# A change to a kernel

A Trainium2 kernel in raw Bass. Each change is traced through the code before it is run; then its result is given, and at the end why.

## The inputs

From the reference program:

~~~python
D_MODEL = 1024
BATCH = 1
SEQ = 512
DEPTH = 2
NSA_HEADS = 8
NSA_GROUPS = 2
NSA_HPG = NSA_HEADS // NSA_GROUPS
NSA_DK = 64
NSA_DV = 64
CMP_BLOCK = 32
CMP_STRIDE = 16
SLC_BLOCK = 64
N_SELECT = 16
WINDOW = 512
MLA_HEADS = 8
MLA_NOPE = 64
MLA_ROPE = 32
MLA_V = 64
MLA_Q_RANK = 384
MLA_KV_RANK = 256
ROPE_THETA = 10000.0
D_FF = 2816
N_MOD = 9
Q_BLOCK = 128
NORM_EPS = 1e-6
IN_SPLITS = (
    NSA_HEADS * NSA_DK,
    NSA_GROUPS * NSA_DK,
    NSA_GROUPS * NSA_DV,
    NSA_GROUPS * NSA_DK,
    NSA_GROUPS * NSA_DV,
    NSA_GROUPS * NSA_DK,
    NSA_GROUPS * NSA_DV,
    3 * NSA_HEADS,
    MLA_Q_RANK,
    MLA_KV_RANK,
    MLA_ROPE,
    2 * D_MODEL,
)
IN_TOTAL = sum(IN_SPLITS)
DEPTH_2 = 1
N_BRANCH = 4
BRANCH_WIDTH = 512
ML_HEADS = 4
ML_DK = 128
ML_DV = 128
FX_HEADS = 4
FX_DH = 128
LRU_WIDTH = 512
LRU_BLOCKS = 8
LRU_BLOCK = 64
CONV_WIDTH = 4
LRU_C = 8.0
GLA_HEADS = 4
GLA_DK = 64
GLA_DV = 128
GLA_RANK = 16
GLA_TAU = 16.0
D_FF_2 = 4 * D_MODEL
CHUNK = 64
def setup_inputs(seed=0):
    out = dict(first_inputs(seed))
    for name, value in second_inputs(seed + 1).items():
        if name != "x":
            out[name + "_2"] = value
    return out
def setup_inputs(seed=0):
    import zlib
    import numpy as np
    out = dict(_drawn_inputs(seed))
    spreads = {}
    factors = {'mla_q_norm': 8.0, 'mla_kv_norm': 3.878, 'fx_qnorm_g_2': 2.933, 'fx_knorm_g_2': 2.751}
    for name, (base, spread) in spreads.items():
        noise = np.random.default_rng([zlib.crc32(name.encode()), seed]).standard_normal(out[name].shape)
        drawn = base * np.exp(spread * noise) if base else spread * noise
        out[name] = __import__('jax').numpy.asarray(drawn.astype(out[name].dtype))
    for name, factor in factors.items():
        out[name] = (out[name] * factor).astype(out[name].dtype)
    return out
~~~

## The kernel

This version passes the check below. Parts that the changes do not touch are left out, as marked.

~~~python
S = 512
DM = 1024
FF1 = 22
FF2 = 32
NRAW = 5
NW = 3
AHEAD = 2
CHUNK_FF = 11
MIX_ADA = 10
def chunks(n, step):
    return [(a, min(step, n - a)) for a in range(0, n, step)]
def plan():
# ... lines 13 to 21 left out
    def ffn(g, u, d, nf, ahead=False):
        for a, n in chunks(nf, CHUNK_FF):
            for j in range(a, a + n):
                if ahead and j < 4:
                    continue
# ... lines 27 to 123 left out
def columns():
    at, n = {}, 0
    for name, w in ([(f"{x}{l}", w) for l in range(2) for x, w in
                       (("bada", 72), ("qn", 3), ("kvn", 2), ("pek", 32), ("pev", 32))]
                    + [("fin", 8), ("n1", 8), ("n2", 8), ("bml", 13), ("bfx", 8), ("blru", 8), ("bgla", 8), ("bg", 32),
# ... lines 129 to 137 left out
    def up(self, *keys, frees=None):
        self.n += 1
        for k in keys + ((("free", frees),) if frees else ()):
            if self.counted:
                assert self.at[k] >= self.n, k
            else:
                self.at[k] = self.n
        return self.sem, 1
# ... lines 146 to 148 left out
    def now(self):
        return self.sem, self.n
# ... lines 151 to 155 left out
    def wait_ge(self, sem, n):
        if self.seen.get(sem.name, 0) < n:
            self.seen[sem.name] = n
            if self.eng is not None:
                self.eng.wait_ge(sem, n)
# ... lines 161 to 202 left out
def program(nc, A, OUT):
# ... lines 204 to 207 left out
    MUL, ADD, SUB, MAX, MIN = ALU.mult, ALU.add, ALU.subtract, ALU.max, ALU.min
    todo = plan()
    cols, ncol = columns()
    slot, before, split = {}, {}, [i for i, t in enumerate(todo) if t[5]]
# ... lines 212 to 228 left out
    acc = sb(top, "acc", [128, 512])
    tmp = [sb(top, f"tmp{i}", [128, 512]) for i in range(4)]
# ... lines 231 to 239 left out
    with ExitStack() as c:
# ... lines 241 to 243 left out
        with ExitStack() as c1:
# ... lines 245 to 256 left out
            with ExitStack() as c2:
# ... lines 258 to 260 left out
                mT = [sb(c2, f"mT{i}", [128, 512]) for i in range(3)] + [acc]
# ... lines 262 to 347 left out
    def sem(name):
        return top.enter_context(nc.semaphore(name))
# ... lines 350 to 354 left out
    s_pe, s_act, s_dve, s_pool = (Signal(sem(n)) for n in ("pe_done", "act_done", "dve_done", "pool_done"))
# ... lines 356 to 382 left out
    def tensor_engine(pe, TE):
# ... lines 384 to 463 left out
        def square_sums(st, o):
            pe.wait_ge(*s_pool["sq", st])
            quarter_sums(o, 0, acc, True, False)
            pe.wait_ge(*s_act["tail", st, 1])
            ins = quarter_sums(o, 0, tmp[1], False, True)
            if st == "s":
                pe.wait_ge(*s_pool["sq fin"])
                quarter_sums(o, 1, more, True, False)
                pe.wait_ge(*s_act["tail fin", 1])
# ... lines 473 to 528 left out
        def ffn(st, last=None, first=False):
# ... lines 530 to 549 left out
            for a0, n in chunks(nf, CHUNK_FF):
                for jj in range(a0, a0 + n):
                    if first and jj < 4:
                        continue
# ... lines 554 to 576 left out
        def mix(l):
# ... lines 578 to 621 left out
            def latent_sums(k0):
                if k0 == 3:
                    o = take(("q2", st))
                    pe.wait_ge(*s_pool["cq", st, 2])
                    quarter_sums(o, 0, acc)
# ... lines 627 to 629 left out
                if k0 == 6:
                    by_token(("ms2", st), acc, 2, s_act["sums", st])
# ... lines 632 to 640 left out
            for h in range(8):
                fm(("uq", st, h), f"uq{l}", 3, h, qh, ql, ("cq", st))
                if h == 2:
                    row(("rk", st), acc)
# ... lines 645 to 740 left out
        def head_norm(br, sq, c):
            fill(c, 4)
            o = take(("hq", br))
            for h in range(4):
                pe.wait_ge(*s_pool["hsq", br, h])
                ins = quarter_sums(o, h, sq(h))
            ins.then_inc(*s_pe.up(("ps", ("hq", br))))
            fill(c, 1)
            by_token(("hs", br), sq(0), 4, s_act["sums", br])
# ... lines 750 to 940 left out
            s_pe.mark(("end", "s"))
            ring[:] = [list(range(8)), 0]
        pe.wait_ge(*IDENT)
        o = take(("ms", "f10", 0))
        for k in range(4):
            pe.wait_ge(*s_dve["sq0 pair", k])
            ins = sums(o, 4 * k, uf(2 * k + 1))
        ins.then_inc(*s_pe.up(("ps", ("ms", "f10", 0))))
        spare = take(("spare", "f10"))
        keep_warm(spare, 1)
        row(("r", "f10"), tmp[3], True)
        keep_warm(spare, 2)
        for l in range(2):
            ffn(f"f1{l}", ("d", "f20", FF1 - CHUNK_FF, 7), l == 0)
            mix(l)
            ffn(f"f2{l}", ("wo", f"m{l}", 7))
        second()
        ffn("up", ("wo", "s", 7))
    def scalar_engine(act, SC):
        tiles = Tiles(todo)
        rounded = [0]
        def get(name, k0, c0, ahead=AHEAD):
            i = tiles.get(name, k0, c0)
            while rounded[0] <= min(i + ahead, len(todo) - 1):
                t = rounded[0]
                rounded[0] += 1
                if todo[t][5]:
                    n = todo[t][2] * todo[t][4]
                    act.wait_ge(*landed(t))
                    if before[t] is not None:
                        act.wait_ge(*s_pe["w", before[t]])
                    SC.activation(wh[slot[t]][:, 0:n], raw[t % NRAW][:, 0:n], ACT.Copy).then_inc(*s_hi.up(("hi", t)))
            return i
        def side(st):
            if tiles.side:
                n, g, k = tiles.side.pop(0)
                if st == "f20" and 8 * g + k == MIX_ADA:
                    act.wait_ge(*table("crow f20"))
                    SC.activation(crow[:], crow[:], ACT.Silu).then_inc(*s_act.up(("crow", st)))
                get(n, 8 * g + k, 0)
        def fm(name, nk, c, k0=0, st=None):
            for a, n in chunks(nk, 8):
                get(name, k0 + a, c * 128)
                side(st)
        def tm(name, nk, per):
            for k0, n in chunks(nk, per):
                get(name, k0, 0)
        def copy(g, dst, src, key, scale=1.0):
            act.wait_ge(*s_pe["ps", g])
            SC.activation(dst, src, ACT.Copy, scale=scale).then_inc(*s_act.up(key, frees=g))
        def apply(st, n, dst, shift=None, before_k=None):
            for k in range(n):
                if before_k:
                    before_k(k)
                act.wait_ge(*s_dve["ap", st, k])
                if shift is None:
                    SC.activation(dst[:, k, :], tmp[k % 4][:], ACT.Copy).then_inc(*s_act.up(("uh", st, k)))
                else:
                    SC.activation(dst[:, k, :], tmp[k % 4][:], ACT.Identity, bias=shift(k), scale=1.0).then_inc(*s_act.up(("uh", st, k)))
        def square(st, m, dst):
            act.wait_ge(*s_pool["sq", st, 5])
            for i in range(2):
                act.wait_ge(*s_dve["x", st, m, i])
                w = slice(256 * i, 256 * i + 256)
# ... lines 1005 to 1010 stand in the diff
        def first_two(st, names, row_copy):
            (n0, c0), (n1, c1) = names
            get(n0, 0, c0 * 128)
            if st == "s":
                act.wait_ge(*s_dve["fin mean"])
                SC.activation(lE[1][:, sl(0)], lE[1][:, sl(0)], ACT.Sqrt).then_inc(*s_act.up(("root", st)))
                SC.activation(lE[1][:, sl(1)], lE[1][:, sl(1)], ACT.Sqrt).then_inc(*s_act.up(("root", "final")))
            else:
                act.wait_ge(*s_pe["ps", ("ms", st)])
                SC.activation(tmp[2][:, sl(0)], bank(("ms", st))[:, 0:128], ACT.Sqrt, bias=small[:, 94:95], scale=1.0 / DM).then_inc(
                    *s_act.up(("root", st), frees=("ms", st)))
            act.wait_ge(*s_pe["ps", ("r", st)])
            SC.activation(fours(row_copy), row_of(st), ACT.Copy).then_inc(*s_act.up(("row", st), *row_freed(st)))
            if st in MOD:
                act.wait_ge(*s_pe["ps", ("shift", st)])
                SC.activation(tmp[3][0:32, 256:512], bank(("shift", st))[0:32, 0:256], ACT.Copy).then_inc(*s_act.up(("shift copied", st)))
            get(n1, 0, c1 * 128)
        def normed(st):
            for k in range(8):
                act.wait_ge(*s_dve["ap", st, k])
                act.wait_ge(*s_pe["first two", st, k])
                if st in MOD:
                    SC.activation(uh[:, k, :], tmp[k % 4][:], ACT.Identity, bias=mod[:, MOD[st] + k:MOD[st] + k + 1], scale=1.0).then_inc(*s_act.up(("uh", st, k)))
                else:
                    SC.activation(uh[:, k, :], tmp[k % 4][:], ACT.Copy).then_inc(*s_act.up(("uh", st, k)))
        def spread(st, dg, wait=None, at=32):
            act.wait_ge(*(wait or s_dve["rstd", st]))
            SC.activation(dg[:, 256:512].rearrange("p (b n) -> p b n", n=128), small[:, at + 2:at + 4].unsqueeze(2).broadcast_to([128, 2, 128]),
                          ACT.Copy).then_inc(*s_act.up(("spread", ("r", st), 1)))
        def ffn(st, after, first=False):
            _, g, u, d, nf = stages[st]
            tiles.side = list(ADA.get(st, []))
            for a0, n in chunks(nf, CHUNK_FF):
                for j in range(n):
                    jj = a0 + j
                    s = tmp[jj % 4]
                    if jj == 1 and u and not first:
                        get(g, 0, 128)
                    elif jj > (0 if u else 1) and not (first and jj < 4):
                        fm(g, 8, jj, 0, st)
                    if not u:
                        act.wait_ge(*s_dve["relu", st, jj])
                        SC.activation(s[:], s[:], ACT.Square).then_inc(*s_act.up(("square", st, jj)))
                        if a0:
                            act.wait_ge(*s_pe["ps", ("d", st, a0 - CHUNK_FF, 7)])
                        act.wait_ge(*s_act["square", st, jj])
                        SC.activation(fh[:, j, :], s[:], ACT.Copy).then_inc(*s_act.up(("hh", st, jj)))
                        continue
                    if jj or first:
                        act.wait_ge(*s_pe["ps", ("g", st, jj)])
                        if jj > 3:
                            act.wait_ge(*s_dve["h", st, jj - 4])
                        SC.activation(s[:], bank(("g", st, jj))[:], ACT.Silu).then_inc(*s_act.up(("gate", st, jj), frees=("g", st, jj)))
                    else:
                        act.wait_ge(*s_dve["scaled", st])
                        SC.activation(s[:], s[:], ACT.Silu, bias=small[:, 80:81]).then_inc(*s_act.up(("gate", st, jj)))
                    if jj == 1 and not first:
                        get(u, 0, 128)
                    elif jj and not (first and jj < 4):
                        fm(u, 8, jj, 0, st)
                    act.wait_ge(*s_dve["prod", st, jj])
                    if a0:
                        act.wait_ge(*s_pe["ps", ("d", st, a0 - CHUNK_FF, 7)])
                    SC.activation(fh[:, j, :], s[:], ACT.Copy).then_inc(*s_act.up(("hh", st, jj)))
                for m in range(8):
                    fm(d, n, m, a0, st)
                    if m == 5 and a0 + n == nf and after:
                        root_ready()
                    if a0 + n == nf and st == "f21":
                        act.wait_ge(*s_dve["x", after, m])
                        if m == 0:
                            SC.activation(more[:], x[:, 0, :], ACT.Square, scale=col("fin")).then_inc(*s_act.up(("fin", 0)))
                        elif m < 7:
                            if m > 2:
                                act.wait_ge(*s_pool["fin", m - 2])
# ... lines 1086 to 1091 stand in the diff
                act.wait_ge(*s_pool["fin", 5])
                for i in range(2):
                    w = slice(256 * i, 256 * i + 256)
                    SC.activation(tmp[3][:, w], x[:, 7, w], ACT.Square, scale=col("fin", 7)).then_inc(*s_act.up(("tail fin", i)))
            while tiles.side:
                side(st)
            s_act.mark(("end", st))
            if after:
                raw_high(after, 7)
            act.wait_ge(*s_pe["end", st])
            act.wait_ge(*s_dve["end", st])
            act.wait_ge(*s_pool["end", st])
        def exps(st, n, u, P, F):
            p = P[n % 4]
            L = 128 * u + 128
            act.wait_ge(*s_dve["s", (st, n)])
            SC.activation(p[:, 0:L], p[:, 0:L], ACT.Exp, bias=few(F, n, 0), scale=-1.0, accum_out=few(F, n, 1)).then_inc(*s_act.up(("e", (st, n))))
        def turned(st, n, u, T):
            L = 128 * u + 128
            act.wait_ge(*s_pe["ps", ("T", (st, n))])
            if n > 2:
                act.wait_ge(*s_pe["pv", (st, n - 3)])
            SC.activation(T[n % 3][:, 0:L], bank(("T", (st, n)))[:, 0:L], ACT.Copy).then_inc(*s_act.up(("pt", (st, n)), frees=("T", (st, n))))
        def mix(l):
            st = f"m{l}"
            for i in range(4):
                if i > 1:
                    fm(f"inA{l}", 8, i)
                    copy(("q", st, i), oA[:, i, :], bank(("q", st, i))[:], ("q", st, i), -0.125)
                else:
                    act.wait_ge(*s_dve["scaled", st, i])
                    SC.activation(oA[:, i, :], oA[:, i, :], ACT.Identity, bias=small[:, 80 + i:81 + i], scale=-0.125).then_inc(*s_act.up(("q", st, i)))
            tiles.side = list(ADA.get(st, []))
            fm(f"inA{l}", 8, 4, 0, st)
            fm(f"inA{l}", 8, 5, 0, st)
            for i in range(2):
                fm(f"inA{l}", 8, 6 + i, 0, st)
                copy(("kk", st, i), kk[:, i, :], bank(("kk", st, i))[:], ("kk", st))
            for j16 in range(2):
                for n in "kv":
                    get(f"c1{n}{l}", 0, j16 * 1024)
            act.wait_ge(*s_pool["z1", st])
            for g in range(2):
                act.wait_ge(*s_pe["ps", ("c1", st, g)])
                for i in range(2):
                    SC.activation(hv[32 * i:32 * i + 31, 64 * g:64 * g + 64], bank(("c1", st, g))[32 * i:32 * i + 31, 0:64], ACT.Gelu_apprx_tanh).then_inc(
                        *s_act.up(("hv", st), frees=("c1", st, g)))
            def down(i):
                fm(f"inB{l}", 8, i, 0, st)
                copy(("dn", st, i), cq[:, i, :] if i < 3 else ckv[:, i - 3, :], bank(("dn", st, i))[:], ("dn", st, i))
            down(0)
            down(1)
            get(f"c2{l}", 0, 0)
            down(2)
            act.wait_ge(*s_dve["pc", st])
            SC.activation(v31(pc), v31(pc), ACT.Exp, scale=-1.0).then_inc(*s_act.up(("pc", st)))
            down(3)
            down(4)
            for k0 in (0, 3, 6):
                get(f"inT{l}", k0, 0)
                if k0 == 0:
                    copy(("q2", st), acc[:, 0:256], bank(("q2", st))[:, 0:256], ("sums", st))
            for b in range(4):
                act.wait_ge(*s_pe["ps", (("inT", st), b)])
# ... lines 1156 to 1161 left out
            for h in range(8):
                fm(f"uq{l}", 3, h)
                if h == 4:
                    apply(("ckv", st), 2, ch)
                for h2 in {4: (1,), 5: (2, 3), 6: (4, 5), 7: (6, 7)}.get(h, ()):
                    act.wait_ge(*s_dve["mk0", st])
                    SC.activation(mk[64:128, h2, :], mk[64:128, 0, :], ACT.Copy).then_inc(*s_act.up(("mkr", st)))
            for i in range(4):
                fm(f"uk{l}", 2, i)
                copy(("uk", st, i), mk[0:64, 2 * i, :], bank(("uk", st, i))[0:64, :], ("mk", st))
            tm(f"uv{l}", 2, 2)
            for b in range(4):
                copy((("uv", st), b), mv[:, b, :], bank((("uv", st), b))[:], ("mv", st))
            act.wait_ge(*s_pe["latent", st])
            def gate(n):
                m, x_ = n // 2, "AB"[n % 2]
                act.wait_ge(*s_pe["ps", ("g" + x_, st, m)])
                SC.activation((sA if n % 2 == 0 else sB)[:, m, :], bank(("g" + x_, st, m))[:], ACT.Tanh, scale=0.5).then_inc(
                    *s_act.up(("g" + x_, st, m), frees=("g" + x_, st, m)))
            def round_exps(r, half):
                for n, kind, h, i, br, g in tiles_of(r)[2 * half:2 * half + 2]:
                    p, L = mP[n % 8], 128 * i + 128
                    act.wait_ge(*s_dve["s", (st, n)])
                    SC.activation(p[:, 0:L], p[:, 0:L], ACT.Exp, bias=two(n, 0), scale=-1.0, accum_out=two(n, 1)).then_inc(*s_act.up(("e", (st, n))))
            def round_turned(r, half):
                for n, kind, h, i, br, g in tiles_of(r)[2 * half:2 * half + 2]:
                    L = 128 * i + 128
                    act.wait_ge(*s_pe["ps", ("T", (st, n))])
                    if n > 3:
                        act.wait_ge(*s_pe["pv", (st, n - 4)])
                    SC.activation(mT[n % 4][:, 0:L], bank(("T", (st, n)))[:, 0:L], ACT.Copy).then_inc(*s_act.up(("pt", (st, n)), frees=("T", (st, n))))
            for r in range(len(rounds) + 2):
                if r >= 2:
                    kind, h, parts = rounds[r - 2]
                    if parts[1] == ((3, 0) if kind == "mla" else (3, 1)):
                        copy(("o", st, kind, h), (oA if kind == "nsa" else oB)[:, h, :], bank(("o", st, kind, h))[:], ("o", st, kind, h))
                if r >= 1:
                    for n, quarter in sum(slots[r - 1], []):
                        if quarter == 3:
                            gate(n)
                for half in range(2):
                    if 1 <= r <= len(rounds):
                        round_turned(r - 1, half)
                    if r < len(rounds):
                        round_exps(r, half)
                for n, quarter in sum(slots[r], []):
                    if quarter == 0:
                        get(f"g{'AB'[n % 2]}{l}", 0, 128 * (n // 2))
            s_act.mark(("attend", st))
            act.wait_ge(*s_pe["attend", st])
            act.wait_ge(*s_dve["attend", st])
            for kind, o, h in (("mla", oB, oBh), ("nsa", oA, oAh)):
                for k in range(4):
                    act.wait_ge(*s_act["o", st, kind, k])
                    SC.activation(h[:, k, :], o[:, k, :], ACT.Copy).then_inc(*s_act.up(("oh", st, kind, k)))
            gate(15)
            for m in range(8):
                fm(f"wb{l}", 4, m)
                fm(f"wa{l}", 4, m)
                act.wait_ge(*s_dve["ysum", st, m])
                SC.activation(yh[:, m, :], sA[:, m, :], ACT.Copy, scale=0.5).then_inc(*s_act.up(("yh", st, m)))
            for m in range(8):
                fm(f"wo{l}", 8, m)
                if m == 5:
# ... lines 1226 to 1231 stand in the diff
            act.wait_ge(*s_pe["end", st])
            act.wait_ge(*s_dve["end", st])
            act.wait_ge(*s_pool["end", st])
        def feature(g, name, i, dst, bias, key, func=ACT.Identity, scale=1.0):
            fm(name, 8, i)
            act.wait_ge(*s_pe["ps", g])
            SC.activation(dst, bank(g)[:], func, bias=bias, scale=scale).then_inc(*s_act.up(key, frees=g))
        def log_sigmoid(t, src, wait, key):
            act.wait_ge(*wait)
            SC.activation(t, src, ACT.Abs).then_inc(*s_act.up((key, "abs")))
            act.wait_ge(*s_act.now())
            SC.activation(t, t, ACT.Exp, scale=-1.0).then_inc(*s_act.up((key, "exp")))
            act.wait_ge(*s_act.now())
            SC.activation(t, t, ACT.Ln, bias=1.0).then_inc(*s_act.up((key, "ln")))
        def settle(c):
            for m in c.settled():
                g = ("zg", c.n, m)
                act.wait_ge(*s_pe["ps", g])
                if c.n:
                    act.wait_ge(*s_dve["merged", c.n - 1, m])
                i = 8 * c.n + m
                SC.activation(sg[:, m, :], bank(g)[:], ACT.Tanh, bias=bgh[:, i:i + 1], scale=0.5).then_inc(*s_act.up(g, frees=g))
        def step(c, n):
            for _ in range(n):
                if c.m < 8:
                    m, k = c.step()
                    if k == 0:
                        get("zg", 0, 128 * (8 * c.n + m))
        def fill(c, n=1):
            for _ in range(n):
                settle(c)
                step(c, 1)
        def tokens(name):
            tm(name, 8, 2)
        def head_norm(br, hs, sq, c):
            settle(c)
            step(c, 4)
            settle(c)
            copy(("hq", br), sq(0), bank(("hq", br))[:], ("sums", br))
            step(c, 4)
            step(c, -c.k % 4)
            settle(c)
            for h in range(4):
                act.wait_ge(*s_dve["hn", br, h])
                SC.activation(bh[:, h, :], hs[:, h, :], ACT.Copy).then_inc(*s_act.up(("yh", br, h)))
                if h == 1:
                    step(c, 4)
        def merge(n, c):
            settle(c)
            while c.m < 8:
                step(c, 4)
                settle(c)
            for m in range(8):
                fm(f"br{n}", 4, m)
                if n == 3:
                    act.wait_ge(*s_dve["merged", 3, m])
                    SC.activation(muh[:, m, :], merged[:, m, :], ACT.Copy, scale=0.5).then_inc(*s_act.up(("muh", m)))
        def barrier(sec):
            s_act.mark(("end", sec))
            act.wait_ge(*s_pe["end", sec])
            act.wait_ge(*s_dve["end", sec])
            act.wait_ge(*s_pool["end", sec])
        def final(k):
            act.wait_ge(*s_dve["u", "s", 7])
            SC.activation(x[:, k, :], x[:, k, :], ACT.Identity, bias=0.0, scale=col("fin", k)).then_inc(*s_act.up(("fx", k)))
        def second():
# ... lines 1298 to 1308 left out
            copy(("r1",), acc[:], bank(("r1",))[:], "rowcopy")
# ... lines 1310 to 1400 left out
                feature(("lr", i), "zlru", i, rR[:, i % 2, :], col("blru", i), ("xb", i))
            for i in range(4):
                feature(("lr", 4 + i), "zlru", 4 + i, rgy[:, i, :], col("blru", 4 + i), ("rgy", i), ACT.Gelu_apprx_tanh)
            c = Clock(2)
            for i in range(4):
                act.wait_ge(*s_pe["ps", ("ga", i)])
                act.wait_ge(*s_dve["rhb"])
                act.wait_ge(*s_dve["rxc", 3])
                SC.activation(rR[:, i, :], bank(("ga", i))[:], ACT.Tanh, bias=rhb[:, i:i + 1], scale=0.5).then_inc(*s_act.up(("rR", i), frees=("ga", i)))
                act.wait_ge(*s_pe["ps", ("gx", i)])
                SC.activation(rI[:, i, :], bank(("gx", i))[:], ACT.Tanh, bias=rhb[:, 4 + i:5 + i], scale=0.5).then_inc(*s_act.up(("rI", i), frees=("gx", i)))
                fill(c)
                act.wait_ge(*s_dve["rlog", i])
                SC.activation(rT[:, i, :], rR[:, i, :], ACT.Tanh, scale=-1.0).then_inc(*s_act.up(("rT", i)))
                SC.activation(rR[:, i, :], rR[:, i, :], ACT.Exp).then_inc(*s_act.up(("ra", i)))
                fill(c)
            fill(c, 4)
            for i in range(4):
                act.wait_ge(*s_dve["rT", i])
                SC.activation(rT[:, i, :], rT[:, i, :], ACT.Sqrt, scale=0.25).then_inc(*s_act.up(("rs", i)))
            for i in range(4):
                act.wait_ge(*s_dve["ry", i])
                SC.activation(bh[:, i, :], rxc[:, i, :], ACT.Copy).then_inc(*s_act.up(("yh", 2, i)))
                fill(c, 3)
            barrier("lr")
            merge(2, c)
            get("gwa", 0, 0)
            for j in range(2):
                act.wait_ge(*s_pe["ps", ("la", j)])
                SC.activation(ggg[:, 1 + j, :], bank(("la", j))[:], ACT.Identity, bias=col("gba", j)).then_inc(*s_act.up(("la", j), frees=("la", j)))
                log_sigmoid(gE[:, j, :], ggg[:, 1 + j, :], s_act["la", j], ("gls", j))
            for i in range(4):
                feature(("gl", i), "zgla", i, gqk[:, i, :], col("bgla", i), ("gqk", i))
            for i in range(2):
                bc, kd = ghs[:, i, :], ghs[:, 2 + i, :]
                act.wait_ge(*s_dve["bc", i])
                SC.activation(gdec[:, i, :].unsqueeze(2), b64(bc)[:, :, 63:64], ACT.Exp).then_inc(*s_act.up(("gdec", i)))
                act.wait_ge(*s_dve["kd raw", i])
                SC.activation(kd, kd, ACT.Exp).then_inc(*s_act.up(("kd", i)))
                SC.activation(gE[:, i, :], bc, ACT.Exp).then_inc(*s_act.up(("gE", i)))
                act.wait_ge(*s_dve["gq", i])
                SC.activation(gE[:, i, :], bc, ACT.Exp, scale=-1.0).then_inc(*s_act.up(("gEn", i)))
            for i in range(4):
                feature(("gl", 4 + i), "zgla", 4 + i, tmp[i][:], col("bgla", 4 + i), ("gs", i))
                act.wait_ge(*s_act.now())
                SC.activation(ggg[:, i, :], tmp[i][:], ACT.Tanh, scale=0.5).then_inc(*s_act.up(("gg", i)))
            tokens("zglaT")
            c = Clock(3)
            for i in range(2):
                act.wait_ge(*s_dve["gk", i])
                copy(("kT", i), gE[:, i, :], bank(("kT", i))[:], ("kdT", i))
            fill(c, 7)
            for h in range(4):
                copy(("go", h), ghs[:, h, :], bank(("go", h))[:], ("ghs", h))
                if h == 1:
                    fill(c, 2)
            head_norm(3, ghs, squared_gla, c)
            barrier("gl")
            merge(3, c)
            act.wait_ge(*s_pe["before merge", 3])
            for m in range(8):
                fm("wo2", 8, m)
                if m == 5:
                    root_ready()
# ... lines 1465 to 1470 stand in the diff
        for k in range(0, 8, 2):
            act.wait_ge(*s_x_at(k))
            SC.activation(uf(k), x[:, k, :], ACT.Square).then_inc(*s_act.up(("sq0", k)))
        act.wait_ge(*table("crow f10"))
        SC.activation(crow[:], crow[:], ACT.Silu).then_inc(*s_act.up(("crow", "f10")))
        spread("f10", tmp[3], s_pool["rstd", "f10"])
        q0 = MOD["f10"]
        def rest(k):
            if k == 1:
                act.wait_ge(*s_dve["ap", "f10", 0])
                copy(("r", "f10"), more[:], bank(("r", "f10"))[:], ("row", "f10"))
            for g in (1, 0):
                get("ada0", 8 * g + k, 0, 0)
            get("gu10", k, 0, 0 if k < 7 else AHEAD)
            act.wait_ge(*s_dve["mod", 0, 1, k])
            act.wait_ge(*s_dve["mod", 0, 0, k])
        apply("f10", 8, uh, lambda k: mod[:, q0 + k:q0 + k + 1], rest)
        for l in range(2):
            if l:
                first_two("f11", (("g11", 0), ("u11", 0)), acc[:])
                normed("f11")
            ffn(f"f1{l}", f"m{l}", l == 0)
            first_two(f"m{l}", ((f"inA{l}", 0), (f"inA{l}", 1)), acc[:])
            normed(f"m{l}")
            mix(l)
            first_two(f"f2{l}", ((f"g2{l}", 0), (f"u2{l}", 0)), acc[:])
            normed(f"f2{l}")
            ffn(f"f2{l}", "f11" if l == 0 else "s")
        first_two("s", (("zml", 0), ("zml", 1)), lE[0][:])
        normed("s")
        second()
        first_two("up", (("up2", 0), ("up2", 1)), acc[:])
        ffn("up", None)
    def vector_engine(dve, V):
        tiles = Tiles(todo)
        rest = [0]
        def get(name, k0, c0, ahead=AHEAD):
            i = tiles.get(name, k0, c0)
            while rest[0] <= min(i + ahead, len(todo) - 1):
                t = rest[0]
                rest[0] += 1
                if todo[t][5]:
                    n, w = todo[t][2] * todo[t][4], slot[t]
                    dve.wait_ge(*s_hi["hi", t])
                    V.tensor_tensor(wl[w][:, 0:n], raw[t % NRAW][:, 0:n], wh[w][:, 0:n].bitcast(F32), SUB).then_inc(*s_lo.up(("lo", t)))
            return i
        def ada(st, l, g, k, ahead=AHEAD):
            i = get(f"ada{l}", 8 * g + k, 0, ahead)
            o = 72 * l + 8 * g + k
            v, op = (1.0, ADD) if g % 3 == 1 else (0.5, MUL) if g in (2, 8) else (0.0, ADD)
            dve.wait_ge(*landed(i))
            dve.wait_ge(*s_act["crow", "f20" if st == "f20" else "f10"])
            V.tensor_tensor_reduce(raw[i % NRAW][:], raw[i % NRAW][:], crow[:], 1.0, 0.0, MUL, ADD, mod[:, o:o + 1]).then_inc(*s_dve.up(("raw", i)))
            dve.wait_ge(*s_dve.now())
            dve.wait_ge(*CONST)
            V.tensor_scalar(mod[:, o:o + 1], mod[:, o:o + 1], col(f"bada{l}", 8 * g + k), v, ADD, op).then_inc(*s_dve.up(("mod", l, g, k)))
        def side(st):
            if tiles.side:
                n, g, k = tiles.side.pop(0)
                ada(st, int(n[3:]), g, k)
        def fm(name, nk, c, k0=0, st=None):
            for a, n in chunks(nk, 8):
                get(name, k0 + a, c * 128)
                side(st)
# ... lines 1535 to 1559 left out
        def first_two(st, names, row_copy):
            (n0, c0), (n1, c1) = names
            get(n0, 0, c0 * 128)
            if st == "s":
# ... lines 1564 to 1567 left out
                V.tensor_scalar(ra, rb, 1e-6, None, MUL).then_inc(*s_dve.up(("mean", "fin")))
                dve.wait_ge(*s_dve["mean", "fin"])
                V.scalar_tensor_tensor(ra, bank(("ms", "s"))[:, 128:256], 1.0 / DM, ra, MUL, ADD).then_inc(*s_dve.up("fin mean", frees=("ms", "s")))
# ... lines 1571 to 1594 left out
        def apply(st, key, src, n, g, dst_h, dst_l, scale, shift=None, before_k=None, after_k=None):
# ... lines 1596 to 1601 left out
            for k in range(n + 1):
# ... lines 1603 to 1613 left out
                elif after_k:
                    continue
# ... lines 1616 to 1626 left out
        def ffn(st, after, first=False):
            _, g, u, d, nf = stages[st]
            tiles.side = list(ADA.get(st, []))
            for a0, n in chunks(nf, CHUNK_FF):
                for j in range(n):
# ... lines 1632 to 1637 left out
                    if u and jj == 0 and not first:
                        for x_, t in (("g", tmp[0]), ("u", tmp[1])):
                            dve.wait_ge(*s_pe["ps", (x_, st, 0)])
                            dve.wait_ge(*s_act["row", st])
                            V.tensor_tensor(t[:], bank((x_, st, 0))[:], acc[:], MUL).then_inc(
# ... lines 1643 to 1654 left out
                    else:
                        dve.wait_ge(*s_pe["ps", ("g", st, jj)])
                        dve.wait_ge(*s_act["row", st])
                        V.scalar_tensor_tensor(s[:], bank(("g", st, jj))[:], 0.0, acc[:], MAX, MUL).then_inc(
                            *s_dve.up(("relu", st, jj), frees=("g", st, jj)))
                    low(fl[:, j, :], s[:], fh[:, j, :], s_act["hh", st, jj], ("h", st, jj))
                for m in range(8):
                    fm(d, n, m, a0, st)
                    gate = mod[:, MOD[st] + 16 + m:MOD[st] + 17 + m] if st in MOD else None
                    update(("d", st, a0, m), m, gate, ("x", after if a0 + n == nf else (st, a0), m))
                    if a0 + n == nf and after:
                        if m == 2 and after in MOD:
                            shift_columns(after)
                        if 0 < m < 7:
                            raw_low(after, m - 1)
# ... lines 1670 to 1672 left out
            if after:
                raw_low(after, 6)
                raw_low(after, 7)
# ... lines 1676 to 1683 left out
            V.tensor_tensor_reduce(P[n % 4][:, 0:L], bank(("S", (st, n)))[:, 0:L], bias, 1.0, 3.0e38, ADD, MIN, few(F, n, 0)).then_inc(
                *s_dve.up(("s", (st, n)), frees=("S", (st, n))))
# ... lines 1686 to 1698 left out
        def mix(l):
            st = f"m{l}"
            for i in range(2):
                dve.wait_ge(*s_pe["ps", ("q", st, i)])
                dve.wait_ge(*s_act["row", st])
                V.tensor_tensor(oA[:, i, :], bank(("q", st, i))[:], acc[:], MUL).then_inc(*s_dve.up(("scaled", st, i), frees=("q", st, i)))
# ... lines 1705 to 1777 left out
            spread(("rk", st), acc, 36)
# ... lines 1779 to 1815 left out
                        V.tensor_tensor_reduce(mP[n % 8][:, 0:L], bank(("S", (st, n)))[:, 0:L], bias, 1.0, 3.0e38, ADD, MIN, two(n, 0)).then_inc(
                            *s_dve.up(("s", (st, n)), *([("slope used", st, h)] if kind == "nsa" else []), frees=("S", (st, n))))
# ... lines 1818 to 1851 left out
            for m in range(8):
                fm(f"wo{l}", 8, m)
                update(("wo", st, m), m, mod[:, MOD[st] + 16 + m:MOD[st] + 17 + m], ("x", f"f2{l}", m))
                if m == 2:
                    shift_columns(f"f2{l}")
                if 0 < m < 7:
                    raw_low(f"f2{l}", m - 1)
            s_dve.mark(("end", st))
            raw_low(f"f2{l}", 6)
            raw_low(f"f2{l}", 7)
# ... lines 1862 to 2131 left out
                                           bank(("ds", i, n % 2))[:, sl(n // 2)], MUL, ADD).then_inc(
                        *s_dve.up(("gst", i), frees=("ds", i, n % 2)))
                fill(c)
            for h in range(4):
                g = ("gS", h)
                dve.wait_ge(*s_pe["ps", g])
                dve.wait_ge(*table("cmask"))
                V.tensor_tensor(tmp[h][:], bank(g)[:], gmask[:], MUL).then_inc(*s_dve.up(("gA", h), frees=g))
                if h % 2:
                    fill(c, 2)
            fill(c, 2)
            head_norm(3, ghs, lambda h: small[:, 72 + h:73 + h], ggg, c)
            barrier("gl")
            merge(3, c)
            for m in range(8):
                fm("wo2", 8, m)
                dve.wait_ge(*s_pool["fx", m])
                update(("wo", "s", m), m, None, ("x", "up", m))
                if m:
                    raw_low("up", m - 1)
            raw_low("up", 7)
            barrier("s")
        V.memset(small[:, 95:96], 0.0).then_inc(*s_dve.up("first"))
        V.memset(small[:, 94:95], 1e-6).then_inc(*s_dve.up("eps"))
        for k in range(1, 8, 2):
            dve.wait_ge(*s_x_at(k))
            V.tensor_tensor(uf(k), x[:, k, :], x[:, k, :], MUL).then_inc(*s_dve.up(("sq0", k)))
            dve.wait_ge(*s_dve.now())
            dve.wait_ge(*s_act["sq0", k - 1])
            V.tensor_tensor(uf(k), uf(k), uf(k - 1), ADD).then_inc(*s_dve.up(("sq0 pair", k // 2)))
        dve.wait_ge(*s_pe["ps", ("ms", "f10", 0)])
        V.reduce_sum(small[:, 0:4], bank(("ms", "f10", 0))[:, 0:16].rearrange("p (k b) -> p b k", b=4), AX.X).then_inc(
            *s_dve.up(("sum", "f10"), frees=("ms", "f10", 0)))
        dve.wait_ge(*s_dve.now())
        V.tensor_scalar(small[:, 0:4], small[:, 0:4], 1.0 / DM, 1e-6, MUL, ADD).then_inc(*s_dve.up(("mean", "f10")))
        ada("f10", 0, 1, 0, 0)
        dve.wait_ge(*s_pool["rstd", "f10"])
        spread(("r", "f10"), tmp[3], 32, range(1))
        def later(k):
            if k:
                ada("f10", 0, 1, k, 0)
            ada("f10", 0, 0, k, 0)
        def split(k):
            get("gu10", k, 0, 0 if k < 7 else AHEAD)
        q0 = MOD["f10"]
        apply("f10", ("u", "f10"), x, 8, ("r", "f10"), uh, ul, lambda k: mod[:, q0 + 8 + k:q0 + 9 + k], lambda k: mod[:, q0 + k:q0 + k + 1], later, split)
        for l in range(2):
            if l:
                first_two("f11", (("g11", 0), ("u11", 0)), acc[:])
            else:
                V.tensor_tensor(small[:, 64:72], col("fin", 0, 8), col("n1", 0, 8), MUL).then_inc(*s_dve.up("fn"))
            ffn(f"f1{l}", f"m{l}", l == 0)
            first_two(f"m{l}", ((f"inA{l}", 0), (f"inA{l}", 1)), acc[:])
            mix(l)
            first_two(f"f2{l}", ((f"g2{l}", 0), (f"u2{l}", 0)), acc[:])
            ffn(f"f2{l}", "f11" if l == 0 else "s")
        first_two("s", (("zml", 0), ("zml", 1)), lE[0][:])
        second()
        first_two("up", (("up2", 0), ("up2", 1)), acc[:])
        ffn("up", None)
    def pool_engine(pool, PO):
        def rstd(key, wait, at, n):
            pool.wait_ge(*wait)
            half = col("half", 0, 4)
            for j in range(n // 4):
# ... lines 2197 to 2211 stand in the diff
        def barrier(sec):
            s_pool.mark(("end", sec))
            pool.wait_ge(*s_pe["end", sec])
            pool.wait_ge(*s_act["end", sec])
            pool.wait_ge(*s_dve["end", sec])
        def mix(l):
            st = f"m{l}"
            pool.wait_ge(*s_dve["u", st, 7])
            PO.memset(kc[:], 0.0).then_inc(*s_pool.up(("z1", st)))
            PO.memset(vc[:], 0.0).then_inc(*s_pool.up(("z1", st)))
            PO.memset(hrep, 0.0).then_inc(*s_pool.up(("z1", st)))
            PO.memset(hv, 0.0).then_inc(*s_pool.up(("z1", st)))
            PO.memset(pc, 0.0).then_inc(*s_pool.up(("zp", st)))
            for i in range(3):
                pool.wait_ge(*s_act["dn", st, i])
                if i == 0:
                    PO.tensor_tensor(acc[:], cq[:, 0, :], cq[:, 0, :], MUL).then_inc(*s_pool.up(("cq", st, 0)))
                    continue
                t = tmp[i % 2]
                PO.tensor_tensor(t[:], cq[:, i, :], cq[:, i, :], MUL).then_inc(*s_pool.up(("cq1", st, i)))
                pool.wait_ge(*s_pool.now())
                PO.tensor_tensor(acc[:], acc[:], t[:], ADD).then_inc(*s_pool.up(("cq", st, i)))
            for i, t in ((3, acc2), (4, tmp[3][:])):
                pool.wait_ge(*s_act["dn", st, i])
                PO.tensor_tensor(t, ckv[:, i - 3, :], ckv[:, i - 3, :], MUL).then_inc(*s_pool.up(("ckv", st, i)))
            rstd(("cq", st), s_dve["mean q", st], 0, 4)
            rstd(("ckv", st), s_dve["mean2", st], 4, 4)
            p5v = p5.rearrange("p (i g h n) -> p i g h n", i=4, g=2, n=32)
            pool.wait_ge(*s_dve["pc", st, "scaled"])
            for g in range(2):
                for i in range(4):
                    PO.tensor_copy(p5v[:, i, g, :, :], pc.rearrange("p (i h g n) -> p i h g n", i=4, h=4, g=2)[:, i, :, g, :]).then_inc(*s_pool.up(("p5", st)))
            pool.wait_ge(*table(f"dist {st}"))
            pool.wait_ge(*s_pe["latent", st])
            pool.wait_ge(*s_dve["mk0", st])
            pool.wait_ge(*s_pool.now())
            for h in range(4):
                for g in range(2):
                    if h > 1:
                        pool.wait_ge(*s_dve["slope used", st, h - 2])
                    PO.tensor_scalar(slope[2 * (h % 2) + g][:], dist[:], -SLOPE[4 * g + h], None, MUL).then_inc(*s_pool.up(("slope", st, h, g)))
            squares(f"f2{l}")
            barrier(st)
        def head_norm(br, hs, sq, wait):
            for h in range(4):
                pool.wait_ge(*wait(h))
                PO.tensor_tensor(sq(h), hs[:, h, :], hs[:, h, :], MUL).then_inc(*s_pool.up(("hsq", br, h)))
            rstd(("h", br), s_dve["mean", "h", br], 0, 16)
        def second():
            pool.wait_ge(*s_act["rowcopy"])
            for k in range(8):
                pool.wait_ge(*s_act["fx", k])
                PO.tensor_tensor(x[:, k, :], x[:, k, :], acc[:], MUL).then_inc(*s_pool.up(("fx", k)))
            for h in range(4):
                for j in range(4):
                    pool.wait_ge(*s_act["lE", h, j])
                    PO.affine_select(out=lE[j][:, 0:128], in_=lE[j][:, 0:128], compare_op=ALU.is_ge, fill=0.0, base=0, pattern=[[1, 128]],
                                     channel_multiplier=-1).then_inc(*s_pool.up(("lE", h, j)))
            head_norm(0, lqk, squared_ml, lambda h: s_dve["hv", h])
            barrier("ml")
            for i in range(8):
                pool.wait_ge(*s_act["xqk", i])
                PO.tensor_tensor(xsq[:, i, :], xqk[:, i, :], xqk[:, i, :], MUL).then_inc(*s_pool.up(("xsq", i)))
            rstd("x", s_dve["mean", "x", 1], 0, 32)
            barrier("fx")
            barrier("lr")
# ... lines 2278 to 2283 left out
        for l in range(2):
# ... lines 2285 to 2288 left out
            barrier(f"f2{l}")
        second()
        s_pool.mark(("end", "up"))
    def sync_engine(sp, SY):
# ... lines 2293 to 2306 left out
        def after(*sections):
# ... lines 2308 to 2317 left out
        for l in range(2):
# ... lines 2319 to 2322 left out
            after(f"f1{l}")
# ... lines 2324 to 2330 left out
            if l == 0:
                upto("g20")
                after("m0")
                tab("crow f20", crow[:], A["crow"])
        for n, j, name, t in (("ml", 0, "zmlT", 1), ("fx", 1, "zfxT", 0), ("gl", 2, "zglaT", 0)):
# ... lines 2336 to 2344 left out
            if n == "gl":
                after("lr")
# ... lines 2347 to 2400 left out
def arrange(x):
# ... lines 2402 to 2482 left out
    put("fin", down(x["final_norm"]))
# ... lines 2484 to 2513 left out
~~~

## The check

Each version is built for the chip and then run in the instruction-level simulator with its race detector on. The run must end, and the outputs must be finite and agree with the reference within bounds. A version can fail by a data race, a semaphore race, a deadlock, NaN or inf, wrong values, a read of memory that it has not written, or a refusal by the build. The simulator fills memory that was never written with NaN and refuses most reads of bytes that still belong to an earlier tile. The race detector takes semaphore waits and drains, with what follows from them, as order. Queue order serves between TensorE's matmuls and transposes, except in the row-tile case below; on another engine it does not order a compute instruction's write after an earlier compute instruction's read, whatever the distance. It also counts as data races, when nothing orders them, two engines on one PSUM bank and 32-partition quadrant, reads included; two matmuls from different row tiles of one tiling mode into one bank and quadrant; and two Pool instructions in which different Q7 cores both read or both write the same 16 partitions, the cores being counted from each operand's start partition. A wait on an engine's compute instruction covers its earlier compute instructions. Most reads of SBUF or PSUM bytes last written under another tensor's name are refused, padding included.

## Change 1, to the kernel above

~~~diff
--- before.py
+++ after.py
@@ -1005,6 +1005,11 @@
                 SC.activation(dst[:, w], x[:, m, w], ACT.Square).then_inc(*s_act.up(("tail", st, i), ("tail", st)))
         def root_ready():
             SC.activation(small[:, 93:94], small[:, 94:95], ACT.Sqrt).then_inc(*s_act.up("root ready"))
+        def row_square(st, m):
+            act.wait_ge(*s_dve["x", st, m])
+            if m > 2:
+                act.wait_ge(*s_pool["sq", st, m - 2])
+            SC.activation(acc[:] if m == 0 else tmp[m % 2][:], x[:, m, :], ACT.Square).then_inc(*s_act.up(("square", st, m)))
         def raw_high(st, m):
             act.wait_ge(*s_dve["x", st, m])
             SC.activation(uh[:, m, :], x[:, m, :], ACT.Copy, scale=scale(st, m)).then_inc(*s_act.up(("raw", st, m)))
@@ -1086,6 +1091,7 @@
                             SC.activation(tmp[2 + m % 2][:], x[:, m, :], ACT.Square, scale=col("fin", m)).then_inc(*s_act.up(("fin", m)))
                     if a0 + n == nf and after and m < 7:
                         raw_high(after, m)
+                        row_square(after, m)
             if after:
                 square(after, 7, tmp[1])
             if st == "f21":
@@ -1226,6 +1232,7 @@
                     root_ready()
                 if m < 7:
                     raw_high(f"f2{l}", m)
+                    row_square(f"f2{l}", m)
             square(f"f2{l}", 7, tmp[1])
             s_act.mark(("end", st))
             raw_high(f"f2{l}", 7)
@@ -1465,6 +1472,8 @@
                 if m == 7:
                     square("up", 7, tmp[1])
                 raw_high("up", m)
+                if m < 7:
+                    row_square("up", m)
             barrier("s")
         act.wait_ge(*s_dve["first"])
         SC.activation(small[:, 95:96], small[:, 95:96], ACT.Silu).then_inc(*s_act.up("first"))
@@ -2197,15 +2206,11 @@
                 a = at + 4 * j
                 PO.tensor_tensor(small[:, 32 + a:36 + a], small[:, a:a + 4], half, ALU.pow).then_inc(*s_pool.up(("rstd", key), ("rstd", key, j)))
         def squares(st, fin=False):
-            for m in range(7):
-                pool.wait_ge(*s_dve["x", st, m])
-                if m == 0:
-                    PO.tensor_tensor(acc[:], x[:, 0, :], x[:, 0, :], MUL).then_inc(*s_pool.up(("sq", st, 0)))
-                    continue
-                t = tmp[m % 2]
-                PO.tensor_tensor(t[:], x[:, m, :], x[:, m, :], MUL).then_inc(*s_pool.up(("sq1", st, m)))
-                pool.wait_ge(*s_pool.now())
-                PO.tensor_tensor(acc[:], acc[:], t[:], ADD).then_inc(*s_pool.up(("sq", st, m), ("sq", st)))
+            for m in range(1, 7):
+                pool.wait_ge(*s_act["square", st, m])
+                if m > 1:
+                    pool.wait_ge(*s_pool["sq", st, m - 1])
+                PO.tensor_tensor(acc[:], acc[:], tmp[m % 2][:], ADD).then_inc(*s_pool.up(("sq", st, m), ("sq", st)))
                 if fin:
                     pool.wait_ge(*s_act["fin", m])
                     PO.tensor_tensor(more[:], more[:], tmp[2 + m % 2][:], ADD).then_inc(*s_pool.up(("fin", m), "sq fin"))
~~~

### Trace

1. The hunks in order.
   - Hunk 1 adds ACT helper `row_square(st, m)`. It writes `acc` (m = 0) or `tmp[m % 2]` from `x[:, m, :]`, waits on `s_dve["x", st, m]` and, for m > 2, on `s_pool["sq", st, m - 2]`, and increments `s_act` under the key `("square", st, m)`.
   - Hunk 2 calls it in ACT `ffn` after `raw_high(after, m)`, m = 0..6, in the last chunk.
   - Hunk 3 calls it in ACT `mix` for `f2{l}`, m = 0..6.
   - Hunk 4 calls it in ACT `second()` for `"up"`, m = 0..6.
   - Hunk 5 rewrites Pool `squares`: the multiplications go, the wait on DVE's x becomes `s_act["square", st, m]`, and only adds remain. The keys `("sq", st, 0)` and `("sq1", st, m)` vanish.

2. Hunk 1, legality. ACT reads SBUF `x[:, m, :]` and writes SBUF `acc` or `tmp[i]`, both [128, 512] tiles. `ACT.Square` from x into `tmp` already stands in `square`. The operands are ordinary ScalarE ones, and no new memory is allocated.

3. Slot reuse in `tmp`, with numbers. m = 0 goes to `acc`, m = 1 to `tmp[1]`, m = 2 to `tmp[0]`, m = 3 to `tmp[1]`. Is the m = 1 square read before m = 3 overwrites it? At m = 3 ACT waits on `s_pool["sq", st, 1]`, the Pool add that reads `tmp[1]`. At m = 6 it waits on `("sq", st, 4)`, the add that read `tmp[0]`. Then `square(st, 7, tmp[1])` waits on `s_pool["sq", st, 5]`, the last reader of `tmp[1]`. The rotation is ordered, provided that the keys mean what they say.

4. Pool's reads. At m = 1 Pool waits on `s_act["square", st, 1]`, and a wait on an engine's compute instruction covers its earlier compute instructions, so the m = 0 write of `acc` is covered too. From m = 2 on, `pool.wait_ge(*s_pool["sq", st, m - 1])` orders the read-modify-write of `acc`. With `fin`, the add into `more` follows as before, under the wait on `s_act["fin", m]`.

5. First writes of `acc` and `tmp` in `ffn`. ACT at m = 0 waits on `s_dve["x", after, 0]`. DVE's update comes after its reads of `acc` in `ffn` and after every `low(fl..., s[:], ...)`, and those wait on ACT's own `("hh", st, jj)`. ACT's earlier reads of `tmp` and DVE's reads are therefore behind that wait. In `mix`, `acc` is also `mT[3]`. ACT has waited on `s_pe["attend", st]` before the wb/wa loop, and the printed lines give no later PE read of it before x.

6. Interleaving in f21. For m = 3 ACT waits on `s_pool["fin", 1]`, writes `tmp[3]`, then calls `raw_high`, then `row_square("s", 3)`, which waits on `("sq", "s", 1)`. Pool's order is sq 1, fin 1, sq 2, fin 2. For fin 1 Pool needs ACT's `("square", "s", 1)` and `("fin", 1)`, both issued at ACT's m = 1. There is no cycle here.

7. Now the key name. `("square", st, m)` is new in `row_square`; does anything else on `s_act` use it? ACT's `ffn` has, in its `if not u:` branch:
   `SC.activation(s[:], s[:], ACT.Square).then_inc(*s_act.up(("square", st, jj)))`
   followed by `act.wait_ge(*s_act["square", st, jj])`. The key is identical wherever `st` matches.

8. For which `st` is `u` empty? The `stages` table is left out. The branch for an empty `u` pairs with DVE's `("relu", st, jj)` path, whose product `MAX, MUL` is the squared-relu network. `first_two("up", (("up2", 0), ("up2", 1)), ...)` takes two columns of one weight, whereas the f stages take a `g` and a `u` weight. The line `jj > (0 if u else 1)` fits that, with columns 0 and 1 already fetched. So the `"up"` stage has no `u`, and it runs `("square", "up", jj)` for jj = 0..31. The other stages named in `row_square` (m0, f20, f11, m1, f21, s) either have a `u` or are not ffn stages, so only `"up"` collides.

9. How does a key resolve when it is raised twice? `up` does `self.n += 1`, and in the uncounted pass `self.at[k] = self.n`: the last increment wins. In the counted pass it only does `assert self.at[k] >= self.n, k`, which an earlier raise of the key satisfies. So the builder does not refuse, and `s_act["square", "up", 1]` names the count reached in `ffn("up")` at jj = 1. That comes after `second()`, `barrier("s")` and `first_two("up")` on ACT's queue.

10. Run hunk 4 with that value. The lines that call `squares("up")` on Pool (2278–2283) are left out. However, ACT's `square("up", 7, tmp[1])` waits on `s_pool["sq", "up", 5]`, and the printed `squares` is what raises that key.
    - Pool at m = 1 waits on `s_act["square", "up", 1]`, a count from `ffn("up")`.
    - ACT does m = 0, 1 and 2 in the `wo2` loop without a Pool wait. At m = 3 `row_square("up", 3)` waits on `s_pool["sq", "up", 1]`.
    - That key belongs to Pool's first add, which stands behind its own wait. Pool waits for an ACT count that lies beyond ACT's present wait.
    
    Neither moves. ACT never reaches `barrier("s")`, so `ffn("up")` never issues its square.

11. Could ACT's count reach the value some other way? The `s_act` count rises only with ACT instructions, and ACT is stopped in program order at m = 3. PE then stalls too, and DVE at `barrier("s")`. Nothing breaks the ring.

12. The removed `("sq", st, 0)` and `("sq1", ...)` keys: the printed waits use `("sq", st)`, `("sq", st, 5)` and the new ones, all still raised. The earlier stages do run: for m0, `("square", "m0", m)` is raised once per m, so those waits resolve correctly.

13. Weighing. The slot rotation, the `acc` accumulation and the f21 interleave close on printed waits. The key shared by `row_square("up", m)` and the squared-relu branch of `ffn("up")` makes Pool wait for a later ACT instruction, while ACT waits for Pool. That holds on every schedule, and no race is seen on the way there. The forecast is a hang near the end of `second()`, in the `wo2` loop.

Verdict before the run: it deadlocks (chance of passing: 4 in 100).

### Result

The version failed with a data race.

~~~text
RaceCondition: Single-core race (core 0)
READ(s_more) without proper synchronization with prior op WRITE(s_more) which is Pool instruction #98, but this READ is only synchronized with Pool instructions through #97.
Prior Instruction I-28688 :  PL TensorTensor out=[dt.float32@s_more_set:[[512, 128], [1, 512]]] in=[dt.float32@s_more_set:[[512, 128], [1, 512]], dt.float32@s_tmp3_set:[[512, 128], [1, 512]]] op=AluOpType.add  update:S[pool_done]++1
Current Instruction I-28692 :  PL TensorTensor out=[dt.float32@s_more_set:[[512, 128], [1, 512]]] in=[dt.float32@s_more_set:[[512, 128], [1, 512]], dt.float32@s_tmp2_set:[[512, 128], [1, 512]]] op=AluOpType.add  update:S[pool_done]++1
~~~

## Trying a fix

The READ(s_more) is Pool's `more` add at m = 2, since it takes `s_tmp2`; the prior WRITE is the add at m = 1, from `s_tmp3`. In order the adds are sq 1 (#97), fin 1 (#98), sq 2 (#99), fin 2 (#100). The change replaced `pool.wait_ge(*s_pool.now())`, which covered #98, by a wait on `s_pool["sq", st, m - 1]`, which stops at #97. Nothing later covers #98: ACT at m = 2 waits on no Pool add. A repair has to cover the previous `more` add; restoring `now()` orders both running sums with one wait. Separately, steps 7 to 10 found the second fault: `("square", "up", m)` also names squares in `ffn("up")`. Both printed uses of the new key are renamed.

~~~diff
--- before.py
+++ after.py
@@ -1010,5 +1010,5 @@
             if m > 2:
                 act.wait_ge(*s_pool["sq", st, m - 2])
-            SC.activation(acc[:] if m == 0 else tmp[m % 2][:], x[:, m, :], ACT.Square).then_inc(*s_act.up(("square", st, m)))
+            SC.activation(acc[:] if m == 0 else tmp[m % 2][:], x[:, m, :], ACT.Square).then_inc(*s_act.up(("row square", st, m)))
         def raw_high(st, m):
             act.wait_ge(*s_dve["x", st, m])
@@ -2208,7 +2208,7 @@
         def squares(st, fin=False):
             for m in range(1, 7):
-                pool.wait_ge(*s_act["square", st, m])
+                pool.wait_ge(*s_act["row square", st, m])
                 if m > 1:
-                    pool.wait_ge(*s_pool["sq", st, m - 1])
+                    pool.wait_ge(*s_pool.now())
                 PO.tensor_tensor(acc[:], acc[:], tmp[m % 2][:], ADD).then_inc(*s_pool.up(("sq", st, m), ("sq", st)))
                 if fin:
~~~

At m = 2 `now()` is #98, so the next `more` add is ordered, and the same holds up to m = 6. It names only Pool instructions already issued, so it adds no ring. The renamed key resolves inside the `wo2` loop, which opens the ring of step 10. No memory is added. What remains is `"up"`, never reached so far: left-out readers of `acc` or `tmp` there likely end at `barrier("gl")` or before DVE's x. Chance of passing: 86 in 100.

The patched version passed the check.

The passing run confirms that `now()` orders the `more` adds and that the `wo2` loop completes with the renamed key; the patched version was not run on a chip. No run tested a version with only the race mended, so the hang is not proven. The race is cured, with more order than needed: in the `fin` case each `acc` add from m = 2 on also waits for the previous `more` add, which it does not touch. The forecast's remark on `"up"` readers guessed at left-out lines.

## Why change 1 failed

The message's rule decides: a Pool read of bytes that an earlier Pool instruction wrote needs a wait or an explicit drain that reaches that write, and Pool's queue order is neither. Before the change, `pool.wait_ge(*s_pool.now())`, issued after `("sq1", st, m)`, covered `("fin", m - 1)` too. On a chip it is open whether this pair goes wrong: both adds use the same partitions, while the stale reads on the Trainium skill's GPSIMD page are between different Q7 cores.

The trace in hindsight. Step 4 went wrong: "With `fin`, the add into `more` follows as before, under the wait on `s_act["fin", m]`." That wait covers ACT's square, not Pool's previous write of `more`. Step 12 listed the removed keys but not the removed `pool.wait_ge(*s_pool.now())`, and step 6 wrote down the order sq 1, fin 1, sq 2, fin 2 without asking which wait reaches fin 1 before fin 2. Step 13's "no race is seen on the way there" is therefore false, and so is its claim that the f21 interleave closes on printed waits.

Steps 7 to 11 found a key raised twice, `("square", "up", m)`. By `self.at[k] = self.n` the later count wins, so a hang in the `wo2` loop remains the likely end of a version with only the race mended; that `"up"` has no `u` is inferred, since the `stages` table is left out. No run reached it: the race, in the `fin` sum for `"s"`, comes before `"up"`. Step 11's remark that DVE would stall at `barrier("s")` is not supported. With ACT stopped at m = 3, DVE's `get` at m = 4 would, if the `wo2` tiles are split and stand in a row in the left-out plan, wait on `s_hi` for a tile that ACT has not rounded, so DVE would stop inside the loop.

To carry over. When a wait on an engine's latest count is replaced by a wait on one named key, list every pair of accesses to the same bytes that the old wait ordered, and check that each is still ordered, by the new key or by another wait.
